# A change to a kernel

A Trainium2 kernel in raw Bass. Each change is traced through the code before it is run; then its result is given, and at the end why.

## The inputs

From the reference program:

~~~python
D_MODEL = 1024
BATCH = 1
SEQ = 1024
DEPTH = 1
D_MIX = D_MODEL
SB_HEAD_DIM = 64
D_SB = D_MIX // 2
SB_HEADS = D_SB // SB_HEAD_DIM
BLOCK_Q = 128
D_LRU = D_MIX // 4
LRU_BLOCKS = 4
LRU_BLOCK = D_LRU // LRU_BLOCKS
LRU_CONV_WIDTH = 4
LRU_C = 8.0
D_CONF = D_MIX // 4
CONF_CONV_WIDTH = 31
D_IN = 3 * D_SB + 2 * D_LRU + 2 * D_CONF
N_GROUPS = 4
EXPERTS_PER_GROUP = 8
N_EXPERTS = N_GROUPS * EXPERTS_PER_GROUP
TOP_K_FINE = 2
D_EXPERT = D_MODEL // 2
MOE_BLOCK = 256
EPS = 1e-6
DEPTH_2 = 2
GRID_W = 64
CTX_LEN = 256
DEEPNORM_ALPHA = (2 * DEPTH_2) ** 0.25
DEEPNORM_BETA = (8 * DEPTH_2) ** -0.25
LN_EPS = 1e-6
N_EVEN = (DEPTH_2 + 1) // 2
N_ODD = DEPTH_2 // 2
GLA_HEADS = 4
GLA_DK = 64
GLA_DV = 128
GLA_QK_W = GLA_HEADS * GLA_DK
GLA_V_W = GLA_HEADS * GLA_DV
GLA_GATE_RANK = 16
GLA_TAU = 16.0
GLA_CHUNK = 64
MLA_HEADS = 8
MLA_NOPE = 64
MLA_ROPE = 32
MLA_V = 64
MLA_Q_RANK = 256
MLA_KV_RANK = 128
MLA_V_W = MLA_HEADS * MLA_V
MLA_SCALE = (MLA_NOPE + MLA_ROPE) ** -0.5
def setup_inputs(seed=0):
    out = dict(first_inputs(seed))
    for name, value in second_inputs(seed + 1).items():
        if name != "x":
            out[name + "_2"] = value
    return out
def setup_inputs(seed=0):
    import zlib
    import numpy as np
    out = dict(_drawn_inputs(seed))
    spreads = {}
    factors = {'k_norm_g': 2.785,
     'lru_ba': 8.0,
     'lru_bx': 6.201,
     'conf_ln_b': 4.255,
     'conf_pw_b': 2.903,
     'ctx_2': 8.0,
     'c_ctx_2': 4.153,
     'ada_b_2': 5.148,
     'gla_b_2': 8.0,
     'gla_norm_g_2': 8.0,
     'mla_q_norm_g_2': 8.0,
     'mla_w_uq_2': 6.905,
     'mla_kv_norm_g_2': 8.0,
     'sgu_b_2': 4.841}
    for name, (base, spread) in spreads.items():
        noise = np.random.default_rng([zlib.crc32(name.encode()), seed]).standard_normal(out[name].shape)
        drawn = base * np.exp(spread * noise) if base else spread * noise
        out[name] = jnp.asarray(drawn.astype(out[name].dtype))
    for name, factor in factors.items():
        out[name] = (out[name] * factor).astype(out[name].dtype)
    return out
~~~

## The kernel

This version passes the check below. Parts that the changes do not touch are left out, as marked.

~~~python
from contextlib import ExitStack
import concourse.bass as bass
from concourse import mybir
F32 = mybir.dt.float32
F32R = mybir.dt.float32r
I32 = mybir.dt.int32
U32 = mybir.dt.uint32
ALU = mybir.AluOpType
ACT = mybir.ActivationFunctionType
AX = mybir.AxisListType.X
ADD, SUB, MUL, MAX, MIN = ALU.add, ALU.subtract, ALU.mult, ALU.max, ALU.min
EPS = 1e-6
# ... lines 13 to 16 left out
    def up(self, *key):
        self.n += self.step
        assert not Signal.settled or self.count[key] == self.n, (self.sem, key)
        self.count[key] = self.n
        return self.sem, self.step
    def at(self, *key):
        return self.sem, self.count[key] if Signal.settled else self.count.get(key, 0)
# ... lines 24 to 26 left out
    def up(self, *key):
        return self.base.up(self.stage, *key)
    def at(self, *key):
        return self.base.at(self.stage, *key)
# ... lines 31 to 42 left out
    def wait_ge(self, sem, value):
        if value > self.had.get(id(sem), 0):
            self.had[id(sem)] = value
            self.e.wait_ge(sem, value)
    def then(self, ins, sig, *key):
        ins.then_inc(*sig.up(*key))
        self.wait_ge(*sig.at(*key))
class Ring:
    def __init__(self, banks):
        self.banks, self.bank, self.before, self.empty = banks, {}, {}, {}
        self.start()
    def start(self):
        self.at, self.held = {}, {}
    def take(self, key, order):
        n = self.at.get(order, 0)
        self.at[order] = n + 1
        return self.take_bank(key, order[n % len(order)])
    def take_bank(self, key, b):
        self.bank[key] = b
        self.before[key] = self.held.get(b)
        self.held[b] = key
        return self.banks[b]
    def ps(self, *key):
        return self.banks[self.bank[key]]
    def emptied(self, *key):
        return self.empty.get(self.before[key], [])
    def frees(self, key, *counts):
        self.empty[key] = list(counts)
# ... lines 71 to 73 left out
T = 1024
NT = 8
D = 1024
# ... lines 77 to 90 left out
    same = (s // 64) == (t // 64)
# ... lines 92 to 122 left out
def build(nc, A, out):
    constants_at = {}
    at = 0
# ... lines 126 to 132 left out
    with ctx:
        MEM = ctx.enter_context(nc.sbuf_tensor("mem", [128, 401 * K4 // 2], F32))
        mem_at = nc.sbuf_base - 401 * K4 * 2
        CS = ctx.enter_context(nc.sbuf_tensor("cst", [128, NC - 256], F32))
        SM = ctx.enter_context(nc.sbuf_tensor("small", [128, 552], F32))
        PSM = ctx.enter_context(nc.psum_tensor("psm", [128, 8, 512], F32))
        PB = Ring([PSM[:, i, :] for i in range(8)])
# ... lines 140 to 146 left out
        def mem(kb, shape, p=128):
            n = 1
            for s in shape:
                n *= s
            o = round(kb * K4)
            ap = MEM[0:p, o:o + n]
            if len(shape) == 2:
                ap = ap.rearrange("p (a b) -> p a b", a=shape[0])
            if len(shape) == 3:
                ap = ap.rearrange("p (a b c) -> p a b c", a=shape[0], b=shape[1])
            return ap
# ... lines 158 to 163 left out
        def cst(name):
            o, n = constants_at[name]
            return CS[:, o:o + n]
# ... lines 167 to 172 left out
        def mm(p, o, l, r, start, stop):
            return p.e.matmul(o, l, r, start=start, stop=stop, skip_group_check=True)
# ... lines 175 to 179 left out
        def take(p, *key, order=ALL):
            ps = PB.take(key, order)
            for count in PB.emptied(*key):
                p.wait_ge(*count)
            return ps
        def take_bank(p, b, *key):
            ps = PB.take_bank(key, b)
            for count in PB.emptied(*key):
                p.wait_ge(*count)
            return ps
# ... lines 190 to 196 left out
        def rsqrt(p, o, src, n, s, *key):
            p.then(p.e.activation(o, src, ACT.Ln, scale=1.0 / n, bias=epsc[0:o.shape[0], 0:1]), s, "ln", *key)
            return p.e.activation(o, o, ACT.Exp, scale=-0.5)
        X = mem(0, [NT, D])
# ... lines 201 to 242 left out
            def frees(self, i, count):
                self.free[i] = count
# ... lines 245 to 263 left out
        slot_in = {kb: load(f"slot{kb}_in") for kb in (64, 72, 80, 88, 96, 104, 112, 128, 144, 147, 160)}
        def piece(kb, src, col, n=256):
# ... lines 266 to 276 left out
        mv = small(16)
        mvv = mv.rearrange("p (t k) -> p t k", k=2)
        rs8 = small(8)
        nb8 = small(8)
        sq8 = small(8)
        def bn_row(p, s, i, src, arrived=None):
# ... lines 283 to 287 left out
            p.e.bn_aggr(mvv[:, i, :], b).then_inc(*s.up("mv", i))
        class Turned:
# ... lines 290 to 310 left out
            def mean_square_vector(self, p, q=None):
                a, b = self.part(q)[0], self.part(q)[-1] + 1
                p.wait_ge(*self.dve.at("mv", b - 1))
                if not self.center:
                    p.then(p.e.tensor_tensor(sq8[:, a:b], mvv[:, a:b, 0], mvv[:, a:b, 0], MUL), self.dve, "sq", q)
                    p.e.tensor_tensor(sq8[:, a:b], sq8[:, a:b], mvv[:, a:b, 1], ADD).then_inc(*self.dve.up("ms", q))
            def stats_scalar(self, p, q=None):
                a, b = self.part(q)[0], self.part(q)[-1] + 1
                if not self.center:
                    p.wait_ge(*self.dve.at("ms", q))
                    src = sq8[:, a:b]
                else:
                    p.wait_ge(*self.dve.at("mv", b - 1))
                    src = mvv[:, a:b, 1]
                rsqrt(p, rs8[:, a:b], src, 1, self.act, "rs", q).then_inc(*self.act.up("rs", q))
            def center_vector(self, p, q=None):
                a, b = self.part(q)[0], self.part(q)[-1] + 1
                p.wait_ge(*self.act.at("rs", q))
                p.e.scalar_tensor_tensor(nb8[:, a:b], mvv[:, a:b, 0], -1.0, rs8[:, a:b], MUL, MUL).then_inc(*self.dve.up("nb", q))
            def norm_vector(self, p, q=None):
                if self.center:
                    p.wait_ge(*self.dve.at("nb", q))
                p.wait_ge(*self.act.at("rs", q))
# ... lines 334 to 340 left out
            def norm_scalar(self, p, q=None):
                if self.center:
                    p.wait_ge(*self.dve.at("nb", q))
                p.wait_ge(*self.act.at("rs", q))
# ... lines 345 to 402 left out
        XRP = mem(160, [2, 1027])
# ... lines 404 to 549 left out
        def qk_tail_tensor(p, k):
            ps = take(p, "qs", k, order=SB_ if k < 14 else LB_)
            p.wait_ge(*in_act.at("sq", k))
            mm(p, ps[:, :], cst("bd64"), sqb[k % 4], True, True).then_inc(*in_pe.up("qs", k))
        SPLIT_AT = {1: 5, 5: 6, 9: 7, 13: 8, 14: 9}
        def project_scalar(p, lru, conf):
# ... lines 556 to 578 left out
            for k, (e, half) in enumerate(QKT):
# ... lines 580 to 582 left out
                p.e.activation(sqb[k % 4], PB.ps("qk", k), ACT.Square).then_inc(*in_act.up("sq", k))
# ... lines 584 to 600 left out
        def qk_tail_scalar(p, k):
# ... lines 602 to 604 left out
            rsqrt(p, rb[k % 2], PB.ps("qs", k), 64, in_act, "r", k).then_inc(*in_act.up("r", k))
# ... lines 606 to 673 left out
        def lru_scalar(p):
# ... lines 675 to 680 left out
            for j in range(2):
                LT = XRP[:, j, 0:1024]
# ... lines 683 to 709 left out
                p.e.activation(LT, LT, ACT.Exp, scale=0.5).then_inc(*lru_act.up("root", j))
                for _ in range(4):
                    yield
        def lru_vector(p):
# ... lines 714 to 729 left out
            for j in range(2):
                LT = XRP[:, j, 0:1024]
                for _ in range(5):
                    yield
                for half in range(2):
                    s0 = slice(512 * half, 512 * half + 512)
                    p.wait_ge(*lru_act.at("2t", j, half))
                    p.e.tensor_tensor(LT[:, s0], LT[:, s0], LTM, SUB).then_inc(*lru_dve.up("one", j, half))
# ... lines 738 to 752 left out
        def conf_tensor(p):
# ... lines 754 to 760 left out
            for half in range(2):
                p.wait_ge(*conf_act.at("sq", half, 1))
# ... lines 763 to 765 left out
                s0 = slice(512 * half, 512 * half + 512)
                p.wait_ge(*conf_dve.at("silu", half, 1))
                p.wait_ge(*pw_in.at())
                for j in range(2):
                    cb = take(p, "cw", half, j, order=AZ)
                    mm(p, cb[:, :], pw[:, 0, 128 * j:128 * j + 128], CA[:, 0, s0], True, False)
                    mm(p, cb[:, :], pw[:, 1, 128 * j:128 * j + 128], CA[:, 1, s0], False, True).then_inc(*conf_pe.up("pw", half, j))
# ... lines 773 to 775 left out
        def conf_scalar(p):
            for _ in range(62):
                yield
            for half in range(2):
                s0 = slice(512 * half, 512 * half + 512)
                for j in range(2):
# ... lines 782 to 784 left out
                    p.e.activation(CQ[:, j, :], CA[:, j, s0], ACT.Square).then_inc(*conf_act.up("sq", half, j))
# ... lines 786 to 790 left out
                rsqrt(p, CR, PB.ps("cs", half), 256, conf_act, "r", half).then_inc(*conf_act.up("r", half))
                PB.frees(("cs", half), conf_act.at("ln", "r", half))
                for j in range(2):
                    p.wait_ge(*conf_dve.at("ln", half, j))
                    p.e.activation(CQ[:, j, :], CA[:, j, s0], ACT.Sigmoid).then_inc(*conf_act.up("e", half, j))
# ... lines 796 to 804 left out
        def conf_vector(p):
# ... lines 806 to 818 left out
            for half in range(2):
                s0 = slice(512 * half, 512 * half + 512)
# ... lines 821 to 826 left out
            for half in range(2):
                s0 = slice(512 * half, 512 * half + 512)
# ... lines 829 to 833 left out
                for j in range(2):
                    p.wait_ge(*conf_act.at("e", half, j))
                    p.e.tensor_tensor(CA[:, j, s0], CA[:, j, s0], CQ[:, j, :], MUL).then_inc(*conf_dve.up("silu", half, j))
# ... lines 837 to 858 left out
        wo_act, wo_dve, wo_pe = [Later(x, "wo") for x in (at_act, at_dve, at_pe)]
        def attention_sync(p):
# ... lines 861 to 864 left out
            for i in range(NT):
                if i == 6:
                    p.wait_ge(*wo_dve.at(1))
                p.e.dma_start(X[:, i, :], xs[:, i, :]).then_inc(*x_in[i].up("again"))
# ... lines 869 to 898 left out
                        out_sums_tensor(p, 0, t, take_bank(p, (7, 0)[t], "on", 0, t))
        def keys_tensor(p, s):
            hp, qt = ITEMS[s]
            n = 128 * qt + 128
            for c in range(1 + qt // 4):
# ... lines 904 to 907 left out
                for h in range(2):
                    q0 = 64 * h
# ... lines 910 to 957 left out
        def attention_scalar(p, conf):
# ... lines 959 to 961 left out
            p.e.activation(STEP[:, 383:384], cst("ident")[:, 127:128], ACT.Copy).then_inc(*at_act.up("step"))
# ... lines 963 to 1026 left out
        def left_vector(p, s):
# ... lines 1028 to 1031 left out
            for h in range(2):
                keep = KP[s % 3][:, h, 0:n][:, ::-1]
                p.e.tensor_tensor_scan(keep, keep, zero.broadcast_to([128, n]), 1.0, MUL, ADD).then_inc(*at_dve.up("left", s, h))
# ... lines 1035 to 1048 left out
        NSQ = [mem(kb, [512]) for kb in (TB, TB + 2, TB + 4, TB + 6, 144, 146, 148, 150)]
        NR = [mem(kb, [512]) for kb in (152, 154, 156, 158, 152, 154)]
        YH = [rounded(48 + 4 * j, 1024) for j in range(8)]
# ... lines 1052 to 1057 stand in the diff
        def out_sums_tensor(p, half, t, ps):
            j0, j1 = GROUPS[t]
            for j in range(j0, j1):
                p.wait_ge(*on_act.at("sq", half, j))
# ... lines 1062 to 1065 left out
        def out_squares_scalar(p, half, t):
# ... lines 1067 to 1069 left out
            for j in range(j0, j1):
                p.e.activation(NSQ[j], yt(j)[:, 512 * half:512 * half + 512], ACT.Square).then_inc(*on_act.up("sq", half, j))
# ... lines 1072 to 1077 left out
        def out_rsqrt(p, half, t):
            j0, j1 = GROUPS[t]
            p.wait_ge(*on_pe.at("sum", half, t))
            rsqrt(p, NR[3 * half + t], PB.ps("on", half, t), 128 * (j1 - j0), on_act, half, t).then_inc(*on_act.up("r", half, t))
# ... lines 1082 to 1089 left out
        def out_lo_vector(p, half, t):
            s0 = slice(512 * half, 512 * half + 512)
            j0, j1 = GROUPS[t]
            for j in range(j0, j1):
                p.wait_ge(*on_act.at("hi", half, j))
                p.e.tensor_tensor(YL[j][:, s0], yt(j)[:, s0], YH[j][:, s0].bitcast(F32), SUB).then_inc(*on_dve.up("lo", half, j))
        def w_out_part(p, i, q, js, ps, first, end):
            for j in js:
                last = mm3(p, ps[:, :], Y2, WO2_, j, slice(128 * i, 128 * i + 128), slice(512 * q, 512 * q + 512),
                           first and j == js[0], end and j == js[-1])
            if end:
                last.then_inc(*wo_pe.up(i, q))
        def w_out_tensor(p):
            own, mixed = (4, 5, 6, 7), (0, 1, 2, 3)
            p.wait_ge(*wo_dve.at(7))
            for i in range(3):
                for q in range(2):
                    ps = take(p, "wo", i, q)
                    for j in own:
                        p.wait_ge(*on_dve.at("lo", 0, j))
                        w_out_part(p, i, q, (j,), ps, j == own[0], False)
                    if i == 0 and q == 0:
                        out_sums_tensor(p, 0, 2, take(p, "on", 0, 2))
            p.wait_ge(*wo_dve.at(3))
            p.wait_ge(*on_dve.at("lo", 0, 3))
            for i in range(3):
                for q in range(2):
                    w_out_part(p, i, q, mixed, PB.ps("wo", i, q), False, True)
# ... lines 1118 to 1127 stand in the diff
                out_hi_scalar(p, 0, t)
            p.wait_ge(*at_dve.at("y", N_AT // 2 - 1))
            out_squares_scalar(p, 0, 2)
# ... lines 1131 to 1141 left out
        def w_out_vector(p):
# ... lines 1143 to 1151 left out
            for i in range(NT):
                p.wait_ge(*x_in[i].at("again"))
                for q in range(2):
                    s_ = slice(512 * q, 512 * q + 512)
                    p.wait_ge(*wo_pe.at(i, q))
                    p.e.tensor_tensor(X[:, i, s_], PB.ps("wo", i, q), X[:, i, s_], ADD).then_inc(*wo_dve.up("x", i, q))
                    PB.frees(("wo", i, q), wo_dve.at("x", i, q))
                if i == 0:
                    for t in range(3):
                        out_rows_vector(p, 1, t)
                    for t in range(3):
# ... lines 1163 to 1175 stand in the diff
            p.e.dma_start(cnd[:, 0:8], A["c_2"][0].rearrange("(p c) -> p c", c=8)).then_inc(*cond_in.up("c"))
            p.e.dma_start(cnd[:, 8:16], A["c_ctx_2"].rearrange("(p c) -> p c", c=8)).then_inc(*cond_in.up("all"))
            p.wait_ge(*on_pe.at("sum", 1, 2))
            p.e.memset(SCP, 0.0).then_inc(*ada_pool_.up("zero"))
        def ada_silu(p):
            p.wait_ge(*cond_in.at("all"))
# ... lines 1182 to 1195 stand in the diff
                    if a < b:
                        p.e.dma_start(dst[:, a - n0:b - n0],
                                      A["ada_w_2"][l].rearrange("(p c) n -> p c n", c=8)[:, 2 * k + h, a - 3072 * l:b - 3072 * l]
                                      ).then_inc(*ada_slot(i).up("ada", i, h, l))
        def ada_landed(i):
            return ada_slot(i).at("ada", i, 1, 0 if i < 4 else 1)
        def ada_sync(p):
# ... lines 1203 to 1210 stand in the diff
                ada_fetch(p, i)
        def ada_tensor(p, i0, i1):
            for i in range(i0, i1):
                g, k = i // 4, i % 4
                ps = take_bank(p, 5 + g, "ada", g) if k == 0 else PB.ps("ada", g)
                if k == 0:
                    p.wait_ge(*ada_act.at("silu"))
# ... lines 1218 to 1224 stand in the diff
                        last = mm(p, ps[32 * j:32 * j + 32, :], SCP[:, 2 * k + h, :], mem(ADA_AT[i][h], [2048])[:, 512 * j:512 * j + 512],
                                  False, k == 3 and h == 1)
# ... lines 1227 to 1232 stand in the diff
                n = 4 * g + j
# ... lines 1234 to 1310 stand in the diff
            for s in shape:
                n *= s
            ap = mem(rt_at[0], list(shape))
# ... lines 1314 to 1316 left out
        L = tmp(8, 36)
        LC, LF = L[:, :, 0:4], L[:, :, 4:36]
        i4 = cst("iota")[:, 0:4].unsqueeze(1).broadcast_to([128, 8, 4])
        i32_ = cst("iota")[:, 0:32].unsqueeze(1).broadcast_to([128, 8, 32])
# ... lines 1321 to 1338 left out
        def onehot(p, o, i, v, n, iota, idx, *key):
            p.then(p.e.tensor_tensor(o, i, bcast(v, n), ALU.is_equal), rt_dve, "eq", *key)
            p.then(p.e.tensor_scalar(o, o, -64.0, 64.0, MUL, ADD), rt_dve, "far", *key)
            p.then(p.e.tensor_tensor(o, o, iota, ADD), rt_dve, "at", *key)
            p.then(p.e.tensor_reduce(idx, o, AX, MIN), rt_dve, "first", *key)
# ... lines 1344 to 1347 left out
            p.then(p.e.tensor_scalar(o, o, 12582912.0, None, SUB), rt_dve, "whole", *key)
        def router_vector(p):
            e = p.e
            p.wait_ge(*n2_pe.at("tokens"))
            for q in range(2):
                last = e.tensor_copy(L[:, 4 * q:4 * q + 4, :], PB.ps("tokens", q)[:, 0:144].rearrange("p (a b) -> p a b", a=4))
            p.then(last, rt_dve, "logits")
            for q in range(2):
                PB.frees(("tokens", q), rt_dve.at("logits"))
            p.then(e.tensor_reduce(mc, LC, AX, MAX), rt_dve, "mc")
            e.tensor_tensor(ec, LC, bcast(mc, 4), SUB).then_inc(*rt_dve.up("ec"))
# ... lines 1359 to 1362 left out
            p.then(e.tensor_copy(mask.rearrange("p a (g e) -> p a g e", g=4), oc.unsqueeze(3).broadcast_to([128, 8, 4, 8])),
# ... lines 1364 to 1400 left out
            p.then(e.scalar_tensor_tensor(OV, PO, -float(CAP), CAPS.unsqueeze(1).broadcast_to([128, 8, 32]), ADD, ALU.is_ge), rt_dve, "over")
            p.then(e.tensor_tensor(OV, OV, BO.unsqueeze(1).broadcast_to([128, 8, 32]), MUL), rt_dve, "moved")
            p.then(e.tensor_tensor(PO, PO, OV, ADD), rt_dve, "slot")
            p.then(e.scalar_tensor_tensor(PO, RANK.unsqueeze(1).broadcast_to([128, 8, 32]), 128.0, PO, MUL, ADD), rt_dve, "place")
            for k, o in enumerate((o1, o2)):
                p.then(e.tensor_tensor(OV, PO, o, MUL), rt_dve, "of", k)
# ... lines 1407 to 1410 left out
            p.then(e.tensor_tensor(RH, cst("iota")[:, 0:NBLK].unsqueeze(1).broadcast_to([128, 16, NBLK]),
                                   BLK.unsqueeze(2).broadcast_to([128, 16, NBLK]), ALU.is_equal), rt_dve, "in block")
            e.tensor_tensor(RH, RH, cst("row").unsqueeze(2).broadcast_to([128, 16, NBLK]), MUL).then_inc(*rt_dve.up("row in block"))
            p.wait_ge(*rt_dve.at("slot in block"))
            for i in range(4):
                s_ = slice(4 * i, 4 * i + 4)
                e.tensor_tensor(SL[:, s_, :], cst("iota").unsqueeze(1).broadcast_to([128, 4, 128]),
                                SLOT[:, s_].unsqueeze(2).broadcast_to([128, 4, 128]), ALU.is_equal).then_inc(*rt_dve.up("in slot", i))
            io15 = cst("iota")[:, 0:15].unsqueeze(2).broadcast_to([128, 15, 32])
            p.then(e.tensor_tensor(EB, NVI.unsqueeze(1).broadcast_to([128, 15, 32]), io15, ALU.is_le), rt_dve, "eb")
# ... lines 1421 to 1442 left out
            p.then(e.tensor_reduce(SPARE, RIVAL, AX, ADD), rt_dve, "order")
# ... lines 1444 to 1448 left out
            p.then(p.e.scalar_tensor_tensor(ROW, ps, -1.0, ROW, ADD, ADD), rt_dve, "row")
# ... lines 1450 to 1462 left out
        def router_tensor(p):
            ps = take(p, "pos", order=FEW)
# ... lines 1465 to 1468 left out
            ps = take(p, "tot", order=FEW)
            p.wait_ge(*rt_dve.at("tot"))
            mm(p, ps[:, 0:32], cst("ones"), TOT, True, True).then_inc(*rt_pe.up("tot"))
        def table_tensor(p):
            ps = take(p, "tab", order=FEW)
# ... lines 1474 to 1478 left out
        def rows_pool(p):
            p.wait_ge(*n2_dve.at("h", 7))
# ... lines 1481 to 1500 left out
        for n, (nm, c, w) in turns:
            if n < NMB:
                for q in range(2):
                    for m, rank in enumerate(BLOCKS[n]):
# ... lines 1505 to 1509 left out
        WE = Pieces("experts", pieces, slot_in)
# ... lines 1511 to 1520 left out
        y_out = [load("y0_out"), load("y1_out")]
        moe_pe, moe_act, moe_dve, moe_pool = sig("moe_pe"), sig("moe_act"), sig("moe_dve"), sig("moe_pool")
# ... lines 1523 to 1530 stand in the diff
                if rank not in whose:
                    p.wait_ge(*rt_dve.at("experts in order"))
# ... lines 1533 to 1538 left out
                WE.fetch(p, i, *first.get(i, []), found=found)
# ... lines 1540 to 1544 left out
        def gather(p, n):
# ... lines 1546 to 1549 left out
            p.e.indirect_dma_start(out=XGB[k], out_offset=None, in_=h2d,
                                   in_offset=bass.IndirectOffsetOnAxis(ap=TAB[:, BLOCK_AT[n]:BLOCK_AT[n] + 1].bitcast(U32), axis=0),
                                   bounds_check=T - 1, oob_is_err=False).then_inc(*rows_in[k].up(n))
        def scatter(p, n):
# ... lines 1554 to 1556 left out
            p.e.indirect_dma_start(out=y2d, out_offset=bass.IndirectOffsetOnAxis(ap=TROW[:, BLOCK_AT[n]:BLOCK_AT[n] + 1].bitcast(U32), axis=0),
                                   in_=YBE[k], in_offset=None, bounds_check=2 * T - 1, oob_is_err=False).then_inc(*y_out[k].up(n))
        def experts_pool(p):
            p.wait_ge(*rt_dve.at("tab"))
            p.wait_ge(*h2_out.at(3))
            p.wait_ge(*h2_rest_out.at(7))
            gather(p, 0)
            p.wait_ge(*ada_pe.at(11))
# ... lines 1565 to 1586 left out
        def turn_tensor(p, n):
            k = n % 2
            p.wait_ge(*rows_in[k].at(n))
            for q in range(2):
                ps = take_bank(p, q, "x", n, q)
                for c in range(4):
                    last = p.e.transpose(ps[:, 128 * c:128 * c + 128], XGB[k][:, 4 * q + c::8], cst("ident"))
# ... lines 1594 to 1600 left out
        def block_products(p, n, ps, x, xf, mine, c, s_, first, end):
            if not whole_weights(n):
                w = WE.two[mine[0]]
                return mm3(p, ps[:, :], Two([x.hi], [x.lo]), Two([w.hi[c]], [w.lo[c]]), 0, slice(0, 128), s_, first, end)
# ... lines 1605 to 1795 left out
        def overflow_pool(p):
            for k in range(2):
                p.e.memset(XGO[k], 0.0).then_inc(*ov_pool.up(k))
            for b in range(NOV):
# ... lines 1800 to 1803 left out
                p.e.indirect_dma_start(out=XGO[k], out_offset=None, in_=h2d,
                                       in_offset=bass.IndirectOffsetOnAxis(ap=TAB[:, NMB + b:NMB + b + 1].bitcast(U32), axis=0),
                                       bounds_check=T - 1, oob_is_err=False).then_inc(*ov_rows[k].up(b))
# ... lines 1807 to 1809 left out
        def overflow_scatter(p, b):
# ... lines 1811 to 1813 left out
            p.e.indirect_dma_start(out=y2d, out_offset=bass.IndirectOffsetOnAxis(ap=TROW[:, NMB + b:NMB + b + 1].bitcast(U32), axis=0),
                                   in_=YBE[k], in_offset=None, bounds_check=2 * T - 1, oob_is_err=False).then_inc(*ov_y[k].up(b))
# ... lines 1816 to 1895 left out
        def moves_pool(p, tiles_):
            for i in tiles_:
                p.e.tensor_copy(XC[i], X[:, i, :]).then_inc(*moe_pool.up("moved", i))
# ... lines 1899 to 2065 left out
        def values_by_chunks(p, tiles_, w, nrm, group, order, then=None):
# ... lines 2067 to 2134 left out
        def latents_tensor(p):
            for t, (src, gain, nj, o, n, k) in enumerate(LATENTS):
                yield
                ps = take(p, "lat", t)
                for j in range(nj):
                    p.wait_ge(*ln_act.at("sq", k + j))
# ... lines 2141 to 2143 left out
        def latents_scalar(p):
# ... lines 2145 to 2151 left out
            for t, (src, gain, nj, o, n, k) in enumerate(LATENTS):
                for j in range(nj):
                    if t >= 3:
                        p.wait_ge(*ln_pe.at(t - 2))
                    p.e.activation(MSQ[(k + j) % 4][:, 0:n], src[:, j, o:o + n], ACT.Square).then_inc(*ln_act.up("sq", k + j))
# ... lines 2157 to 2160 left out
                rsqrt(p, MR[t % 2][:, 0:n], PB.ps("lat", t)[:, 0:n], 128 * nj, ln_act, t).then_inc(*ln_act.up("r", t))
# ... lines 2162 to 2370 left out
        def differences_vector(p, u):
# ... lines 2372 to 2378 left out
            p.e.tensor_tensor(KD[:, 0:256], GB[:, ce:ce + 1].broadcast_to([128, 256]), GB[:, 0:256], SUB).then_inc(*gl_dve.up("kd", u, 1))
# ... lines 2380 to 2623 left out
            p.e.tensor_copy(SS[:, state_order(k)[0], :], PB.ps("s0", u)[:, 0:128]).then_inc(*gl_dve.up("s", u, 0))
# ... lines 2625 to 2639 left out
        def gla_norm_vector(p, tau, heads):
            for n_ in heads:
                h, s0 = 2 * tau + n_ // 2, slice(512 * (n_ % 2), 512 * (n_ % 2) + 512)
# ... lines 2643 to 2647 left out
                p.e.tensor_tensor(YG[:, h, s0], nbuf(tau, n_), GG[:, h, s0], MUL).then_inc(*gl_dve.up("y", tau, n_))
# ... lines 2649 to 2671 left out
        ROPES = [(g_, half) for g_ in range(2) for half in range(2)]
# ... lines 2673 to 2677 left out
        def up_sync(p):
# ... lines 2679 to 2698 left out
            for i in range(NT):
                p.wait_ge(*x_in[i].at("kept"))
                p.e.dma_start(X[:, i, :], x2d[i]).then_inc(*x_in[i].up("x2"))
        UB = (2, 3, 0, 1, 4)
        def up_tensor(p):
# ... lines 2704 to 2712 left out
            for name, a, b in UP:
# ... lines 2714 to 2734 left out
                else:
                    ps = take(p, "mv", a, order=UB)
                    mm(p, ps[:, :], CKV[:, 128 * a:128 * a + 128], WKVV, True, True).then_inc(*up_pe.up("mv", a))
# ... lines 2738 to 2742 left out
        def up_scalar(p):
# ... lines 2744 to 2746 left out
            for name, a, b in UP:
# ... lines 2748 to 2766 left out
                else:
                    p.wait_ge(*up_pe.at("mv", a))
                    p.e.activation(MV[:, a, :], PB.ps("mv", a), ACT.Copy).then_inc(*up_act.up("mv", a))
# ... lines 2770 to 2778 left out
        def turned_queries_scalar(p, a, b):
            k, s0 = ROPES.index((a, b)), slice(512 * b, 512 * b + 512)
            p.wait_ge(*up_dve.at("qr", k))
            for q in (1, 3):
                p.e.activation(QT[64:96, 4 * a + q, s0], RQ[k % 2][32 * q:32 * q + 32, :], ACT.Copy).then_inc(*up_act.up("qt", k, q))
        def up_vector(p):
            gla_read(p)
            p.wait_ge(*rope_in.at())
            for half in range(2):
                s0 = slice(512 * half, 512 * half + 512)
# ... lines 2789 to 2793 left out
                p.e.tensor_tensor(RT1[64:96, :], PB.ps("kr", half)[64:96, :], ROP[64:96, 1, s0], MUL).then_inc(*up_dve.up("krs", half))
# ... lines 2795 to 2798 left out
            for name, a, b in UP:
# ... lines 2800 to 2809 left out
                elif name == "rope":
                    k, s0 = ROPES.index((a, b)), slice(512 * b, 512 * b + 512)
                    p.wait_ge(*up_pe.at("qp", k))
                    p.wait_ge(*(up_dve.at("qr", k - 1) if k else up_dve.at("kr", 1)))
                    p.e.tensor_tensor(RT1, PB.ps("qp", k), ROP[:, 1, s0], MUL).then_inc(*up_dve.up("qs", k))
# ... lines 2815 to 2818 left out
                    p.e.tensor_copy(QT[64:96, 4 * a + 2, s0], RQ[k % 2][64:96, :]).then_inc(*up_dve.up("qt", k))
# ... lines 2820 to 2838 left out
        def up_done(p):
            p.wait_ge(*up_pe.at("mv", 9))
            p.wait_ge(*up_act.at("mv", 9))
# ... lines 2842 to 2881 left out
        def ones_scalar(p, n):
            P, hd = divmod(n, 2)
            p.e.activation(KHI[P][hd][96:97, :], cst("ones")[96:97, 0:1].broadcast_to([1, 1280]), ACT.Copy).then_inc(*ml_act.up("ones", P, hd))
# ... lines 2885 to 2981 left out
        def scores_of_pair(p, t):
            hp, half, i = STEPS[t]
            P, s0, k0 = hp % 2, slice(512 * half, 512 * half + 512), slice(128 * i, 128 * i + 128)
            for hd in range(2):
# ... lines 2986 to 2993 left out
                mm(p, ps[:, :], KLO[h][0:96, k0], QHI[P][hd][0:96, s0], False, True).then_inc(*ml_pe.up("s", t, hd))
# ... lines 2995 to 3006 left out
        def values_tensor(p, t):
# ... lines 3008 to 3011 left out
            p.wait_ge(*up_act.at("mv", 9))
# ... lines 3013 to 3032 left out
        def latent_scalar(p):
            p.wait_ge(*up_pe.at("mv", 9))
# ... lines 3035 to 3087 left out
        class Post:
# ... lines 3089 to 3105 left out
            def rows_sync(self, p):
                l = self.layer
                p.wait_ge(*ada_out.at(11))
                p.e.dma_start(self.G, ada_d[l, 0:1, 2048:3072].broadcast_to([128, 1024])).then_inc(*self.rows_in[0].up())
                p.e.dma_start(self.P1, A["post_ln_g_2"][l:l + 1, :].broadcast_to([128, 1024])).then_inc(*self.rows_in[1].up())
                p.e.dma_start(self.P2, A["post_ln_b_2"][l:l + 1, :].broadcast_to([128, 1024])).then_inc(*self.rows_in[2].up())
# ... lines 3112 to 3155 left out
            def scalar(self, p, beside=lambda i: None):
                for i in range(NT):
                    p.wait_ge(*self.dve.at("mv", i))
                    rsqrt(p, rs8[:, i:i + 1], mvv[:, i, 1:2], 1, self.act, i).then_inc(*self.act.up("r", i))
# ... lines 3160 to 3167 left out
            def vector(self, p, beside=lambda i: None):
                self.before(p)
                p.wait_ge(*self.rows_in[0].at())
                for i in range(NT):
# ... lines 3172 to 3184 left out
                    p.e.scalar_tensor_tensor(nb8[:, i:i + 1], mvv[:, i, 0:1], -1.0, rs8[:, i:i + 1], MUL, MUL).then_inc(*self.dve.up("nb", i))
# ... lines 3186 to 3246 left out
        def odd_sync(p):
            for i in range(NT):
# ... lines 3249 to 3253 left out
                p.e.dma_start(x3d[i], X[:, i, :]).then_inc(*x_in[i].up("kept again"))
            p.wait_ge(*nO.pe.at(0, 7))
            p.e.dma_start(DFC, A["k_small"][:, NC - 256:NC]).then_inc(*dfc_in.up())
            p.e.dma_start(SGUB, A["sgu_b_2"].rearrange("a g t -> a (g t)").broadcast_to([128, 512])).then_inc(*sgub_in.up())
# ... lines 3258 to 3331 left out
        def odd_scalar(p):
# ... lines 3333 to 3351 left out
            for n, (name, j0) in enumerate(CHANNELS):
                if n == 4:
                    p.wait_ge(*od_dve.at("mv", 31))
                    rsqrt(p, VR, VMV[:, :, 1], 1, od_act, "v").then_inc(*od_act.up("vr"))
# ... lines 3356 to 3416 left out
        def odd_vector(p):
# ... lines 3418 to 3429 left out
            for i in range(8):
                p.wait_ge(*od_act.at("v", i))
                for g_ in range(4):
                    n_ = 4 * i + g_
                    p.then(p.e.bn_stats(VST[:, n_, :], VT[:, i, 128 * g_:128 * g_ + 128]), od_dve, "bn", n_)
                    p.e.bn_aggr(VMV[:, n_, :], VST[:, n_, :]).then_inc(*od_dve.up("mv", n_))
# ... lines 3436 to 3493 left out
        def spatial_vector(p):
            p.wait_ge(*sgub_in.at())
            for g_ in range(4):
                for half in range(2):
                    k = 2 * g_ + half
                    u = UT[:, g_, half_of(half)]
                    bb = SGUB[:, 128 * g_:128 * g_ + 128].unsqueeze(1).broadcast_to([128, 4, 128])
# ... lines 3501 to 3530 left out
        def out_sync(p):
# ... lines 3532 to 3537 left out
            p.wait_ge(*h2_out.at(3))
            p.wait_ge(*h2_rest_out.at(7))
# ... lines 3540 to 3557 left out
        def tensor(e):
# ... lines 3559 to 3561 left out
            project_tensor(p, lru_tensor(p), conf)
            attention_tensor(p, conf)
# ... lines 3564 to 3572 stand in the diff
            even_tensor(p, latents_tensor(p))
            gla_tensor(p)
# ... lines 3575 to 3637 left out
        for engine in (tensor, scalar, vector, gpsimd, sync):
# ... lines 3639 to 3665 left out
~~~

## The check

Each version is built for the chip and then run in the instruction-level simulator with its race detector on. The run must end, and the outputs must be finite and agree with the reference within bounds. A version can fail by a data race, a semaphore race, a deadlock, NaN or inf, wrong values, a read of memory that it has not written, or a refusal by the build. The simulator fills memory that was never written with NaN and refuses most reads of bytes that still belong to an earlier tile.

## Change 1, to the kernel above

~~~diff
--- before.py
+++ after.py
@@ -1052,6 +1052,7 @@
         YL = [rounded(32 + 4 * j if j < 4 else 152.25 + 4 * j, 1024) for j in range(8)]
         Y2, WO2_ = Two(YH, YL), Two(WH, WL)
         GROUPS = ((4, 6), (6, 8), (0, 4))
+        WOB = (0, 1, 2, 3)
         on_pe, on_act, on_dve = sig("on_pe"), sig("on_act"), sig("on_dve")
         def yt(j):
             return YT[:, j, :] if j < 4 else YB[:, j - 4, :] if j < 6 else YC[:, j - 6, :]
@@ -1118,10 +1119,17 @@
                 if i == 0:
                     for t in range(3):
                         out_sums_tensor(p, 1, t, take(p, "on", 1, t))
+            ada_tensor(p, 0, 2)
             for i in range(3, NT):
                 p.wait_ge(*on_dve.at("lo", i // 4, 3))
                 for q in range(2):
-                    w_out_part(p, i, q, own + mixed, take(p, "wo", i, q), True, True)
+                    w_out_part(p, i, q, own + mixed, take(p, "wo", i, q, order=WOB), True, True)
+                if i == 3:
+                    ada_tensor(p, 2, 3)
+                elif i == 4:
+                    ada_tensor(p, 3, 4)
+                elif i == 5:
+                    rows_turned_tensor(p, 0, (4, 6))
         def w_out_scalar(p):
             attention_read(p)
             for t in range(2):
@@ -1163,13 +1171,19 @@
                         out_lo_vector(p, 1, t)
                 p.wait_ge(*wo_dve.at("x", i, 1))
                 bn_row(p, n2_dve, i, X[:, i, :])
+                for g, (a, b) in enumerate(ROWS):
+                    if i == b - 1:
+                        rows_square_vector(p, g)
+                        if g == 1:
+                            rows_turned_vector(p, 0)
+                        rows_scaled_vector(p, g)
         ada_d = nc.dram_tensor("ada_d", [2, 2, 3072], F32).ap()
         cnd = small(16)
         SCP = mem(192.5, [8, 32])
-        BIA = mem(193.5, [512], p=12)
+        BIA = mem(193.5, [256], p=24)
         ARW = [mem(kb, [512]) for kb in (32, 51.5, 53.5)]
-        ADA_AT = [(144, 152), (184.5, 104), (64, 72), (80, 88), (160, 168), (112, 120), (184.5, 176), (64, 72), (80, 88), (160, 168), (112, 120),
-                  (184.5, 176)]
+        ADA_AT = [(144, 152), (184.5, 104), (184.5, 104), (144, 152), (64, 72), (80, 88), (160, 168), (112, 120), (176, 96), (64, 72), (80, 88), (160, 168)]
+        ADA_AFTER = {2: 1, 3: 0, 9: 4, 10: 5, 11: 6}
         cond_in, bias_in, ada_out = load("cond_in"), load("ada_bias_in"), load("ada_out")
         ada_pe, ada_act, ada_pool_ = sig("ada_pe"), sig("ada_act"), sig("ada_pool")
         def ada_pool(p):
@@ -1182,14 +1196,13 @@
             p.wait_ge(*ada_pool_.at("zero"))
             p.e.activation(SCP[:, :, 0:2], cnd.rearrange("p (m c) -> p c m", m=2), ACT.Silu).then_inc(*ada_act.up("silu"))
         def ada_slot(i):
-            return slot_in[{184.5: 104}.get(ADA_AT[i][0], ADA_AT[i][0])]
+            return slot_in[{184.5: 104, 176: 96}.get(ADA_AT[i][0], ADA_AT[i][0])]
         def ada_fetch(p, i):
             g, k = i // 4, i % 4
-            if i >= 5:
-                p.wait_ge(*ada_pe.at(i - 5))
-            if i == 5:
-                p.wait_ge(*n2_pe.at("t", 0, 7))
-                p.wait_ge(*h2_out.at(3))
+            if i in ADA_AFTER:
+                p.wait_ge(*ada_pe.at(ADA_AFTER[i]))
+            elif i >= 2:
+                p.wait_ge(*wo_pe.at(7, 1))
             for h in range(2):
                 dst, n0 = mem(ADA_AT[i][h], [2048]), 2048 * g
                 for l, (a, b) in enumerate(((n0, min(n0 + 2048, 3072)), (max(n0, 3072), n0 + 2048))):
@@ -1203,8 +1216,8 @@
             p.wait_ge(*on_dve.at("y", 1, 3))
             ada_fetch(p, 0)
             p.wait_ge(*on_pe.at("sum", 1, 2))
+            p.e.dma_start(BIA, A["ada_b_2"].rearrange("l (h n) -> (l h) n", n=256)).then_inc(*bias_in.up())
             ada_fetch(p, 1)
-            p.e.dma_start(BIA, A["ada_b_2"].rearrange("l (h n) -> (l h) n", n=512)).then_inc(*bias_in.up())
             p.e.dma_start(G2R, A["norm2_g"].broadcast_to([128, 1024])).then_inc(*g2_in.up())
             norm2_sync(p)
             for i in range(2, 12):
@@ -1218,7 +1231,9 @@
                     p.wait_ge(*bias_in.at())
                     for j in range(4):
                         n = 4 * g + j
-                        mm(p, ps[32 * j:32 * j + 32, :], cst("ident")[0:12, n:n + 1].broadcast_to([12, 32]), BIA, True, False)
+                        for v in range(2):
+                            mm(p, ps[32 * j:32 * j + 32, 256 * v:256 * v + 256],
+                               cst("ident")[0:24, 2 * n + v:2 * n + v + 1].broadcast_to([24, 32]), BIA, v == 0, False)
                 p.wait_ge(*ada_landed(i))
                 for h in range(2):
                     for j in range(4):
@@ -1227,6 +1242,7 @@
                 last.then_inc(*ada_pe.up(i))
         def ada_rows(p, g):
             p.wait_ge(*ada_pe.at(4 * g + 3))
+            p.wait_ge(*wo_pe.at(7, 1))
             p.then(p.e.activation(ARW[g], PB.ps("ada", g), ACT.Copy), ada_act, "rows", g)
             PB.frees(("ada", g), ada_act.at("rows", g))
             for j in range(4):
@@ -1234,77 +1250,104 @@
                 p.e.dma_start(ada_d[n // 6, :, 512 * (n % 6):512 * (n % 6) + 512], ARW[g][32 * j:32 * j + 2, :]).then_inc(*ada_out.up(n))
         h2d = nc.dram_tensor("h2d", [T, D], F32).ap()
         y2d = nc.dram_tensor("y2d", [2 * T, D], F32).ap()
-        H2T = mem(128, [8, T])
-        WR = mem(33, [8, 36])
+        H2T = [mem(kb, [8, 512]) for kb in (144, 128)]
+        WR = mem(194.5, [8, 36])
         G2R = mem(196, [1024])
-        H2 = [mem(kb, [D]) for kb in (112, 116, 120, 124, 96, 100, 104, 108)]
+        H2 = [mem(kb, [D]) for kb in (184.5, 188.5, 104, 108)] * 2
+        ROWS = ((0, 4), (4, 6), (6, 7), (7, 8))
         LT = mem(60, [512])
         FEW = (0, 1, 2, 3, 4)
         wr_in, g2_in, h2_out, h2_rest_out = load("wr_in"), load("g2_in"), load("h2_out"), load("h2_rest_out")
         n2_pe, n2_act, n2_dve = sig("n2_pe"), sig("n2_act"), sig("n2_dve")
         def norm2_sync(p):
-            p.wait_ge(*wo_pe.at(7, 1))
             p.e.dma_start(WR[:, :, 0:4], A["router_coarse"][0].rearrange("(p c) g -> p c g", c=8)).then_inc(*wr_in.up("c"))
             p.e.dma_start(WR[:, :, 4:36], A["router_fine"][0].rearrange("(p c) g -> p c g", c=8)).then_inc(*wr_in.up("all"))
+        def rows_square_vector(p, g):
+            a, b = ROWS[g]
+            p.wait_ge(*n2_dve.at("mv", b - 1))
+            p.then(p.e.tensor_tensor(sq8[:, a:b], mvv[:, a:b, 0], mvv[:, a:b, 0], MUL), n2_dve, "sq", g)
+            p.e.tensor_tensor(sq8[:, a:b], sq8[:, a:b], mvv[:, a:b, 1], ADD).then_inc(*n2_dve.up("ms", g))
+        def rows_scaled_vector(p, g):
+            a, b = ROWS[g]
+            p.wait_ge(*n2_act.at("rs", g))
+            p.wait_ge(*g2_in.at())
+            if g == 0:
+                p.wait_ge(*ada_pe.at(2))
+            else:
+                p.wait_ge(*n2_pe.at("t", 0, 7))
+                p.wait_ge(*h2_out.at(3))
+            for i in range(a, b):
+                p.e.scalar_tensor_tensor(H2[i], X[:, i, :], rs8[:, i:i + 1], G2R, MUL, MUL).then_inc(*n2_dve.up("h", i))
+        def rows_turned_vector(p, q):
+            for c in range(1, 8, 2):
+                p.wait_ge(*n2_pe.at("t", q, c))
+                p.wait_ge(*(wo_pe.at(7, 1) if q else ada_pe.at(3)))
+                p.e.tensor_copy(H2T[q][:, c, :], PB.ps("h2", q, c)).then_inc(*n2_dve.up("t", q, c))
+                PB.frees(("h2", q, c), n2_dve.at("t", q, c))
         def norm2_vector(p):
-            p.wait_ge(*n2_dve.at("mv", 7))
-            p.then(p.e.tensor_tensor(sq8, mvv[:, :, 0], mvv[:, :, 0], MUL), n2_dve, "sq")
-            p.e.tensor_tensor(sq8, sq8, mvv[:, :, 1], ADD).then_inc(*n2_dve.up("ms"))
-            p.wait_ge(*n2_act.at("rs"))
-            p.wait_ge(*g2_in.at())
-            for q in range(2):
-                for j in range(4):
-                    i = 4 * q + j
-                    if i == 6:
-                        p.wait_ge(*ada_pe.at(1))
-                    p.e.scalar_tensor_tensor(H2[i], X[:, i, :], rs8[:, i:i + 1], G2R, MUL, MUL).then_inc(*n2_dve.up("h", i))
-                for c in range(1, 8, 2):
-                    p.wait_ge(*n2_pe.at("t", q, c))
-                    p.e.tensor_copy(H2T[:, c, 512 * q:512 * q + 512], PB.ps("h2", q, c)).then_inc(*n2_dve.up("t", q, c))
-                    PB.frees(("h2", q, c), n2_dve.at("t", q, c))
+            rows_turned_vector(p, 1)
+        def rows_turned_scalar(p, q):
+            for c in range(0, 8, 2):
+                p.wait_ge(*n2_pe.at("t", q, c))
+                p.wait_ge(*(wo_pe.at(7, 1) if q else ada_pe.at(3)))
+                p.e.activation(H2T[q][:, c, :], PB.ps("h2", q, c), ACT.Copy).then_inc(*n2_act.up("t", q, c))
+                PB.frees(("h2", q, c), n2_act.at("t", q, c))
+        def rows_root_scalar(p, g):
+            a, b = ROWS[g]
+            p.wait_ge(*n2_dve.at("ms", g))
+            rsqrt(p, rs8[:, a:b], sq8[:, a:b], 1, n2_act, "rs", g).then_inc(*n2_act.up("rs", g))
+        def rows_out_scalar(p, g):
+            for i in range(*ROWS[g]):
+                p.wait_ge(*n2_dve.at("h", i))
+                p.e.dma_start(h2d[128 * i:128 * i + 128, :], H2[i]).then_inc(*(h2_rest_out if g else h2_out).up(i))
         def norm2_scalar(p):
             ada_silu(p)
             p.e.preload_act_table_set(LN_EXP)
-            p.wait_ge(*n2_dve.at("ms"))
-            rsqrt(p, rs8, sq8, 1, n2_act, "rs").then_inc(*n2_act.up("rs"))
-            for q in range(2):
+            rows_root_scalar(p, 0)
+            rows_out_scalar(p, 0)
+            rows_root_scalar(p, 1)
+            rows_turned_scalar(p, 0)
+            rows_out_scalar(p, 1)
+            rows_root_scalar(p, 2)
+            rows_out_scalar(p, 2)
+            rows_root_scalar(p, 3)
+            rows_out_scalar(p, 3)
+            logits_scalar(p, 0)
+            rows_turned_scalar(p, 1)
+            logits_scalar(p, 1)
+            PB.frees(("logits",), n2_act.at("logits", 1))
+        def logits_scalar(p, q):
+            s0 = slice(256 * q, 256 * q + 256)
+            p.wait_ge(*n2_pe.at("logits", q))
+            p.e.activation(LT[0:36, s0], PB.ps("logits")[0:36, s0], ACT.Copy)
+            p.e.activation(LT[64:100, s0], PB.ps("logits")[64:100, s0], ACT.Copy).then_inc(*n2_act.up("logits", q))
+        def rows_turned_tensor(p, q, order):
+            for c in range(8):
+                ps = take(p, "h2", q, c, order=order)
                 for j in range(4):
-                    i = 4 * q + j
-                    p.wait_ge(*n2_dve.at("h", i))
-                    p.e.dma_start(h2d[128 * i:128 * i + 128, :], H2[i]).then_inc(*(h2_rest_out if q else h2_out).up(i))
-                for c in range(0, 8, 2):
-                    p.wait_ge(*n2_pe.at("t", q, c))
-                    p.e.activation(H2T[:, c, 512 * q:512 * q + 512], PB.ps("h2", q, c), ACT.Copy).then_inc(*n2_act.up("t", q, c))
-                    PB.frees(("h2", q, c), n2_act.at("t", q, c))
-            p.wait_ge(*n2_pe.at("logits"))
-            p.e.activation(LT[0:36, :], PB.ps("logits")[0:36, :], ACT.Copy)
-            p.e.activation(LT[64:100, :], PB.ps("logits")[64:100, :], ACT.Copy).then_inc(*n2_act.up("logits"))
-            PB.frees(("logits",), n2_act.at("logits"))
-        def norm2_tensor(p):
-            ada_tensor(p, 0, 2)
-            for q in range(2):
-                for c in range(8):
-                    ps = take(p, "h2", q, c, order=FEW)
-                    for j in range(4):
-                        p.wait_ge(*n2_dve.at("h", 4 * q + j))
-                        last = p.e.transpose(ps[:, 128 * j:128 * j + 128], H2[4 * q + j][:, c::8], cst("ident"))
-                    last.then_inc(*n2_pe.up("t", q, c))
-                ada_tensor(p, 2 + q, 3 + q)
-            ps = take(p, "logits", order=FEW)
+                    p.wait_ge(*n2_dve.at("h", 4 * q + j))
+                    last = p.e.transpose(ps[:, 128 * j:128 * j + 128], H2[4 * q + j][:, c::8], cst("ident"))
+                last.then_inc(*n2_pe.up("t", q, c))
+        def logits_tensor(p, q):
+            ps = PB.ps("logits") if q else take_bank(p, 7, "logits")
             p.wait_ge(*wr_in.at("all"))
             for c in range(8):
-                for q in range(2):
-                    p.wait_ge(*(n2_dve if c % 2 else n2_act).at("t", q, c))
-                    last = mm(p, ps[64 * q:64 * q + 36, :], WR[:, c, :], H2T[:, c, 512 * q:512 * q + 512], c == 0, c == 7)
-            last.then_inc(*n2_pe.up("logits"))
-            p.wait_ge(*n2_act.at("logits"))
+                p.wait_ge(*(n2_dve if c % 2 else n2_act).at("t", q, c))
+                for r in range(2):
+                    last = mm(p, ps[64 * r:64 * r + 36, 256 * q:256 * q + 256], WR[:, c, :], H2T[q][:, c, 256 * r:256 * r + 256],
+                              c == 0, c == 7)
+            last.then_inc(*n2_pe.up("logits", q))
+        def norm2_tensor(p):
+            logits_tensor(p, 0)
+            rows_turned_tensor(p, 1, FEW)
+            logits_tensor(p, 1)
             for i in range(NT):
-                q0 = 64 * (i // 4)
-                ps = PB.ps("tokens", i // 4) if i % 4 else take(p, "tokens", i // 4, order=FEW)
-                last = p.e.transpose(ps[:, 36 * (i % 4):36 * (i % 4) + 36], LT[q0:q0 + 36, 128 * (i % 4):128 * (i % 4) + 128],
-                                     cst("ident")[q0:q0 + 36, q0:q0 + 36])
+                q, r, o = i // 4, 64 * (i % 4 // 2), 256 * (i // 4) + 128 * (i % 2)
+                p.wait_ge(*n2_act.at("logits", q))
+                ps = PB.ps("tokens", q) if i % 4 else take(p, "tokens", q, order=FEW)
+                last = p.e.transpose(ps[:, 36 * (i % 4):36 * (i % 4) + 36], LT[r:r + 36, o:o + 128], cst("ident")[r:r + 36, r:r + 36])
             last.then_inc(*n2_pe.up("tokens"))
-            ada_tensor(p, 4, 8)
+            ada_tensor(p, 4, 9)
         rt_at = [34.5]
         def tmp(*shape):
             n = 1
@@ -1523,8 +1566,7 @@
         def cols(parts, n):
             return [x[:, 128 * c:128 * c + 128] for x in parts for c in range(n)]
         def experts_sync(p):
-            first = {0: [n2_pe.at("t", 1, 7), h2_rest_out.at(7)], 1: [ada_pe.at(7)], 2: [ada_pe.at(8)],
-                     3: [ada_pe.at(10)], 4: [n2_pe.at("logits")], 5: [n2_pe.at("logits")], 6: [ada_pe.at(9)]}
+            first = {0: [ada_pe.at(8), h2_rest_out.at(7), n2_pe.at("t", 1, 7)], 1: [ada_pe.at(9)], 2: [ada_pe.at(10)], 3: [ada_pe.at(7)], 4: [n2_pe.at("logits", 1)], 5: [n2_pe.at("logits", 1)], 6: [ada_pe.at(11)]}
             whose = {r: r for r in range(HEADS)}
             for i in range(len(pieces)):
                 nm, c, rows_, rank, n = source[i]
@@ -3564,9 +3606,8 @@
             w_out_tensor(p)
             norm2_tensor(p)
             router_tensor(p)
-            ada_tensor(p, 8, 10)
+            ada_tensor(p, 9, 12)
             table_tensor(p)
-            ada_tensor(p, 10, 12)
             experts_tensor(p)
             context_tensor(p)
             overflow(p, "tensor", overflow_tensor)
~~~

### Trace

1. Hunks in order.
- `WOB = (0, 1, 2, 3)` is a new bank order.
- `w_out_tensor` gains `ada_tensor(p, 0, 2)`, WOB takes for i=3..7, and ada pieces 2 and 3 and the first row transposes on banks (4, 6).
- `w_out_vector` gains the row norms by group.
- BIA becomes 24x256. `ADA_AT`, `ADA_AFTER`, `ada_slot` and the `ada_fetch` waits change. The BIA load moves ahead of fetch 1, and two bias matmuls replace one.
- `ada_rows` gains a wait on `wo_pe.at(7, 1)`.
- H2T splits into 144 and 128. WR moves to 194.5. H2 becomes four buffers used twice. Logits move to bank 7 in two halves.
- `experts_sync` waits are renumbered, and the tensor order of ada 9..11 and the table changes.

2. Small buffers, in KiB. SCP is 8·32·4 = 1 KiB at 192.5..193.5. BIA is 256·4 = 1 KiB at 193.5..194.5. WR is 8·36·4 = 1152 bytes at 194.5..195.625. G2R is 196..200, and MEM ends at 200.5. Nothing overlaps. `norm2_sync` lost its `wo_pe.at(7, 1)` wait, which guarded the old address 33 inside YL[0]. The new WR touches neither YL (32..48, 168.25..184.25) nor YH (48..80). Its load follows `p.wait_ge(*on_pe.at("sum", 1, 2))` on the same queue. Users of the last 128 bytes before that point are in lines left out.

3. Is the bias still right? `(l h) n` with n=256 gives 24 rows, and 512-block n is rows 2n and 2n+1, at most 23. For v=0, `start` clears the has_written bits of the whole bank in quadrant j and writes columns 0:256. For v=1, start is false and the bits of columns 256:512 are clear, so it overwrites. The Trainium skill's PSUM page states this overwrite where a bit is clear. The later weight matmuls then accumulate on all 512 columns. Ident rows 0:24 match BIA's 24 partitions.

4. Fetch slots. Pieces 0 and 3 are at (144, 152); pieces 1 and 2 at (184.5, 104). `ADA_AFTER` makes 2 wait for ada 1 and 3 for ada 0. Pieces 4..8 come after `wo_pe.at(7, 1)`, landing at 64..80, 80..96, 160..176, 112..128, and 176..184 with 96..104. Pieces 9, 10 and 11 reuse the slots of 4, 5 and 6 and wait for exactly those. Semaphores: 176 maps to slot 96 and 184.5 to slot 104, both in `slot_in`. Each second increment on a slot is issued after a product that waited on the first landing, so counts cannot mix.

5. Can PE hang in `ada_tensor(p, 0, 2)`? It needs silu, bias and fetches 0 and 1. Silu follows `w_out_scalar`, whose work depends on half-1 sums that PE issued at i=0. Bank 5 needs its previous holder freed. The wo tiles 0..2 are complete by then, and the vector engine drains them before its i=3 work. Part of `w_out_scalar` is left out; nothing printed there needs a later PE product.

6. Vector at i=3 runs `rows_square_vector(0)`, then waits for rs, G2R and `ada_pe.at(2)`. PE reaches piece 2 directly after wo(3,0) and wo(3,1), which use banks 0 and 1. Wo(4) uses 2 and 3, and wo(5) uses 0 and 1 again after x(3,*), which vector has already counted before blocking. The scalar order is root 0, out 0, root 1. No cycle appears.

7. At i=5 PE transposes c=0 into bank 4, c=1 into bank 6, and c=2 waits for c=0 to be freed by scalar. Scalar does `rows_root_scalar(p, 1)` first, needing ms 1, which vector produces before `rows_turned_vector(p, 0)`. Scalar then drains the even c and vector the odd c. Both wait for `ada_pe.at(3)`, issued at i=4. Vector next waits rs 1, already issued by scalar, so the middle trip closes. At i=6 and i=7, roots 2 and 3 follow rows_out 1 and 2 in the same order as vector's h writes.

8. H2 reuse. Tile 0 writes 184.5 only after `ada_pe.at(2)`, the last reader of piece 2. Tile 4 overwrites it after `n2_pe.at("t", 0, 7)` and `h2_out.at(3)`, so both the transposes and all four stores have landed. Tiles 6 and 7 take 104 and 108 under the same waits. H2T[0] covers 144..160 after piece 3 is consumed. H2T[1] at 128..144 waits for `wo_pe.at(7, 1)`, in case weights live there.

9. Does scalar read bank 7 for logits 0 while PE writes logits 1 there? PE's first half-1 matmul waits `n2_act.at("t", 1, 0)`. Scalar issues that after `logits_scalar(p, 0)`, and the queue is strict FIFO with one cumulative count, so the wait covers the read. The c=0 start of half 1 clears bits only, leaving the finished half-0 data. After c=0 of each partition group, accumulation runs only on columns 256:512.

10. Token mapping: r selects 256 tokens inside half q. Tile 5 gives q=1, r=0, o=256+128=384, and H2T[1] columns 128:256 went there. Tile 7 gives r=64, o=384, also right. The output columns 36·(i%4) match the unchanged router copy. LT at 60..62 lies in YH[3], but `n2_pe` logits come after every wo matmul in PE order.

11. Banks at the end: ada 1 takes bank 6 after h2(0,7), freed by vector; ada 2 takes bank 7 after logits, freed with count `logits, 1`. FEW uses 0..4, clear of ada. ARW overlays YL and YH, and the new wait in `ada_rows` closes that.

12. Expert pieces: the old waits place piece 0 at 96..112, 1 at 64, 2 at 80, 3 at 112, 4 and 5 over H2T, 6 at 160. The new last readers are ada 8 plus H2 tiles 6 and 7, then ada 9, 10, 7, logits 1, ada 11. The new `first` names each of them. PE runs ada 9..11 before the table, and their fetches wait only on ada 4..6, so the pool's `ada_pe.at(11)` is reachable.

13. The riskiest new access is the second life of H2 and of the fetch buffers under it. It is closed by `p.wait_ge(*ada_pe.at(2))` for the first life and the `t, 0, 7` and `h2_out.at(3)` pair for the second. No fault was found in the printed lines; residual doubt lies in lines left out that may name a changed key or hold the bytes of WR. The forecast is a pass.

Verdict before the run: it passes the check (chance of passing: 80 in 100).

### Result

The version failed with a data race.

~~~text
PsumBankConflict: PSUM bank conflict (core 0): PE WRITE(psm) and the earlier PE WRITE(psm) both use PSUM bank 4, partitions 0-31, and nothing orders them: the earlier instruction is PE instruction #2226 and engine PE is only synchronized with PE instructions through #2208. PSUM collision: two Tensor Engine matmuls from different row tiles (stationary operands at SBUF partitions 0 and 64, tiling mode 64x128) write the same PSUM bank quadrant (partitions 0-127 and 0-127) without ordering. The PE array runs different row tiles of one tiling mode concurrently; on trn2 this is NRT error 1004 (PSUM_COLLISION) at 4 or more fp32 columns per matmul and silently wrong sums at 1-2 columns.
Prior Instruction I-2752 :  PE Matmult out=[dt.float32@psm_set+2084:[[4096, 128], [1, 36]]] in=[dt.float32@cst_set:[[1328, 36], [1, 36]], dt.float32@mem_set+15488:[[51328, 36], [1, 128]]] start_tensor_calc=True stop_tensor_calc=True is_transpose=True tile_size=(64, 128) tile_position=(0, 0) 
Current Instruction I-2753 :  PE Matmult out=[dt.float32@psm_set+2120:[[4096, 128], [1, 36]]] in=[dt.float32@cst_set+85056:[[1328, 36], [1, 36]], dt.float32@mem_set+3300352:[[51328, 36], [1, 128]]] start_tensor_calc=True stop_tensor_calc=True is_transpose=True tile_size=(64, 128) tile_position=(64, 0) 
~~~

## Trying a fix

The message reports two PE writes to PSUM bank 4 with stationary operands at SBUF partitions 0 and 64. The prior output offset is 2084 = 2048 + 36, so token tile i=1; the current one is 2120 = 2048 + 72, so i=2. The change set `r` to `64 * (i % 4 // 2)` but still took the bank by `q`, so tiles 0, 1 (row tile 0) and 2, 3 (row tile 64) share bank 4. Before, `q0 = 64 * (i // 4)` gave each bank one row tile. Tiles 4..7 repeat the slip. Queue order does not keep row tiles apart. The repair must give each row tile its own bank; keying "tokens" by `i % 4 // 2` keeps the two-half logits. `router_vector` must then read tiles 4q+2k and 4q+2k+1 from bank k, columns 72q to 72q+72. The printed logits products contract 128 partitions and the bias products start at partition 0.

~~~diff
--- before.py
+++ after.py
@@ -1343,8 +1343,9 @@
             logits_tensor(p, 1)
             for i in range(NT):
-                q, r, o = i // 4, 64 * (i % 4 // 2), 256 * (i // 4) + 128 * (i % 2)
+                q, k, o = i // 4, i % 4 // 2, 256 * (i // 4) + 128 * (i % 2)
+                r, a = 64 * k, 36 * (2 * q + i % 2)
                 p.wait_ge(*n2_act.at("logits", q))
-                ps = PB.ps("tokens", q) if i % 4 else take(p, "tokens", q, order=FEW)
-                last = p.e.transpose(ps[:, 36 * (i % 4):36 * (i % 4) + 36], LT[r:r + 36, o:o + 128], cst("ident")[r:r + 36, r:r + 36])
+                ps = take(p, "tokens", k, order=FEW) if i in (0, 2) else PB.ps("tokens", k)
+                last = p.e.transpose(ps[:, a:a + 36], LT[r:r + 36, o:o + 128], cst("ident")[r:r + 36, r:r + 36])
             last.then_inc(*n2_pe.up("tokens"))
             ada_tensor(p, 4, 9)
@@ -1394,5 +1395,7 @@
             p.wait_ge(*n2_pe.at("tokens"))
             for q in range(2):
-                last = e.tensor_copy(L[:, 4 * q:4 * q + 4, :], PB.ps("tokens", q)[:, 0:144].rearrange("p (a b) -> p a b", a=4))
+                for k in range(2):
+                    last = e.tensor_copy(L[:, 4 * q + 2 * k:4 * q + 2 * k + 2, :],
+                                         PB.ps("tokens", k)[:, 72 * q:72 * q + 72].rearrange("p (a b) -> p a b", a=2))
             p.then(last, rt_dve, "logits")
             for q in range(2):
~~~

Tiles 0, 1, 4, 5 now write one bank from row tile 0 and tiles 2, 3, 6, 7 another from row tile 64, so no token bank sees both. The number of takes and the two freed keys stay the same. Four copies fill all eight rows of `L`, and the wait on the last still follows them all. The new risk is a wrong column or row, which the index arithmetic excludes; later faults hidden by this stop, in left-out lines, weigh more. Chance of passing: 75 in 100.

The patched version passed the check.

The run confirms that giving each row tile its own token bank closes the conflict; the patched version was not run on a chip. The patch cures the fault and keeps the two-half logits and every moved piece. Separate banks were one repair and not the only one, as the "must" of the try suggests: a wait on the completion of one row tile's writes before the other's would also order them. The costs in the code are small: the second token bank is taken at tile 2 instead of tile 4, and four vector copies replace two. Tiles 4..7 were mended with it. No printed line shows another place to mend.

## Why change 1 failed

The deciding rule stands in the message and the Trainium skill's PSUM page: TensorE writes from different row tiles of one tiling mode must not hit one bank quadrant unordered. Before the change, `q0 = 64 * (i // 4)` and `PB.ps("tokens", i // 4)` moved together, so each bank had one row tile. The fault is one that a chip can meet: each transpose writes 36 fp32 columns, and the skill's page reports error 1004 from 4 columns up.

The trace in hindsight. Step 10 failed. It checked the token mapping and the output columns, and found both right, but never asked which row tile each transpose uses. It left unexamined whether PE order alone makes successive writes to one bank safe. Listing `r` beside the bank for i=1 and i=2 would have shown the fault. Step 13's "No fault was found in the printed lines" missed this fault, which stands in the printed diff, so its forecast of a pass is false; its riskiest access was the wrong one.

To carry over. When a change regroups small transposes or matmuls whose operands start at different partitions, such as 0 and 64 here, list the row tile against the PSUM bank and quadrants for each one: two row tiles of one tiling mode must not write one bank quadrant without ordering, and the PE queue alone does not give that ordering.
